# A change to a kernel

A Trainium2 kernel in raw Bass. Each change is traced through the code before it is run; then its result is given, and at the end why.

## The inputs

From the reference program:

~~~python
D_MODEL = 1024
BATCH = 1
SEQ = 512
DEPTH = 1
DEC_BATCH = 1
DEC_SEQ = 32
PAST_LEN = 512
CHUNK = 64
HEAD_DIM = 64
A_HEADS = 8
A_KV = 2
A_GROUP = A_HEADS // A_KV
WINDOW = 128
WIN_CHUNKS = WINDOW // CHUNK
BAND = (WIN_CHUNKS + 1) * CHUNK
B_HEADS = 8
B_KV = 2
B_GROUP = B_HEADS // B_KV
IDX_HEADS = 8
IDX_DIM = 64
TOPK_MAX = 256
Q_BLOCK = 128
N_BUCKETS = 32
MAX_DIST = 128
PLE_DIM = 256
N_GROUPS = 4
EXP_PER_GROUP = 8
N_EXPERTS = N_GROUPS * EXP_PER_GROUP
TOP_K_IN_GROUP = 2
D_EXPERT = 512
MOE_BLOCK = 128
EPS = 1e-6
ATTN_SCALE = HEAD_DIM ** -0.5
IDX_SCALE = IDX_DIM ** -0.5
IDX_HEAD_SCALE = IDX_HEADS ** -0.5
A_Q_W = A_HEADS * HEAD_DIM
A_KV_W = A_KV * HEAD_DIM
B_Q_W = B_HEADS * HEAD_DIM
B_KV_W = B_KV * HEAD_DIM
IDX_Q_W = IDX_HEADS * IDX_DIM
IN_WIDTHS = (A_Q_W, A_KV_W, A_KV_W, B_Q_W, B_KV_W, B_KV_W, IDX_Q_W, IDX_DIM, IDX_HEADS, D_MODEL, D_MODEL)
IN_SPLITS = tuple(int(v) for v in np.cumsum(IN_WIDTHS)[:-1])
IN_W = int(sum(IN_WIDTHS))
~~~

The reference program's inputs, by name, type and shape:

~~~text
x_prompt: float32 [1, 512, 1024]
x_sample: float32 [1, 32, 1024]
cache_win_k: float32 [1, 1, 128, 2, 64]
cache_win_v: float32 [1, 1, 128, 2, 64]
cache_k: float32 [1, 1, 512, 2, 64]
cache_v: float32 [1, 1, 512, 2, 64]
cache_idx_k: float32 [1, 1, 512, 64]
p_prompt: float32 [1, 1, 512, 256]
p_sample: float32 [1, 1, 32, 256]
rel_bias: float32 [32, 16]
g_attn: float32 [1, 1024]
w_in: float32 [1, 1024, 4168]
attn_sink: float32 [1, 8]
w_branch_a: float32 [1, 512, 1024]
w_branch_b: float32 [1, 512, 1024]
w_out: float32 [1, 1024, 1024]
g_ffn: float32 [1, 1024]
w_group: float32 [1, 1024, 4]
b_group: float32 [1, 4]
w_router: float32 [1, 1024, 32]
b_router: float32 [1, 32]
w_up: float32 [1, 32, 1024, 512]
w_gate: float32 [1, 32, 1024, 512]
w_down: float32 [1, 32, 512, 1024]
g_ple: float32 [1, 1024]
w_ple_gate: float32 [1, 1024, 1024]
w_ple: float32 [1, 256, 1024]
g_final: float32 [1024]
~~~

## The kernel

This version passes the check below. Parts that the changes do not touch are left out, as marked.

~~~python
from contextlib import ExitStack
import math
import numpy as np
import concourse.bass as bass
from concourse import mybir
F32 = mybir.dt.float32
BF16 = mybir.dt.bfloat16
F32R = mybir.dt.float32r
I32 = mybir.dt.int32
U32 = mybir.dt.uint32
ALU = mybir.AluOpType
ACT = mybir.ActivationFunctionType
AX = mybir.AxisListType.X
P = 128
D = 1024
KD = D // P
NP = 512
NS = 32
NT = NP + NS
HALF = NT // 2
FRONT = 2 * P
TILES = 5
# ... lines 23 to 41 left out
QW = 256
CHUNKS = 2 * D // QW
# ... lines 44 to 47 left out
IW_SCALE = HEADS ** -0.5 * HD ** -0.5
BLK = 64
MAIN = EXPERTS * BLK
OVER = 2 * NT // BLK
COLS = EXPERTS + OVER
PLACES = 3
# ... lines 54 to 59 stand in the diff
LOGITS_BANK = [6, 7, 6, 2, 4]
RANKS_BANK, RANKS = [3, 3, 3, 6, 6], 64
C_QA, C_KVA, C_QB, C_KVB, C_IQ, C_IK, C_GA, C_GB = 0, 512, 768, 1280, 1536, 2048, 2120, 3144
IKW = HD + HEADS
INPUTS = ['x_prompt', 'x_sample', 'cache_win_k', 'cache_win_v', 'cache_k', 'cache_v', 'cache_idx_k', 'p_prompt',
          'p_sample', 'rel_bias', 'g_attn', 'w_in', 'attn_sink', 'w_branch_a', 'w_branch_b', 'w_out', 'g_ffn',
          'w_group', 'b_group', 'w_router', 'b_router', 'w_up', 'w_gate', 'w_down', 'g_ple', 'w_ple_gate', 'w_ple',
          'g_final']
OUTPUTS = [('y_prompt', (1, NP, D)), ('y_sample', (1, NS, D)),
# ... lines 69 to 84 left out
class Use:
    def __init__(self, slot, fill, by, out, before):
        self.slot, self.fill, self.by, self.out, self.before = slot, fill, by, out, before
def ring(uses, slots):
    said, done, order = {}, {}, []
    for n, (name, by) in enumerate(uses):
        done[by] = done.get(by, 0) + 1
        before = (order[n - slots].by, order[n - slots].out) if n >= slots else None
# ... lines 93 to 97 left out
WIDE, WIDE_DONE = ring(
# ... lines 99 to 103 left out
NARROW, NARROW_DONE = ring(
# ... lines 105 to 139 left out
LAST, LAST_DONE = ring(
    [(('pT', 0), 'act'), (('pT', 1), 'act'), (('pp', 0), 'act'), (('pp', 1), 'act'), (('h3T', 0), 'dve'), (('pp', 2), 'act'),
     (('h3T', 4), 'dve'), (('gate', 0), 'act'), (('h3T', 1), 'dve'), (('pp', 4), 'act'), (('gate', 4), 'act'),
     (('h3T', 2), 'dve'), (('gate', 1), 'act'), (('h3T', 3), 'dve'), (('pp', 3), 'act'), (('gate', 2), 'act'),
     (('gate', 3), 'act')], 4)
# ... lines 145 to 156 left out
def _program(nc, A, ctx):
# ... lines 158 to 169 left out
    def rounded(v, stage="merge"):
        at = v.offset - v.offset // v.ap[0][0] * v.ap[0][0]
        for lo, hi, t in twins[(v.tensor.name, stage)]:
            if lo <= at < hi:
                return bass.AP(tensor=t, offset=v.offset // v.ap[0][0] * (hi - lo) + at - lo,
                               ap=[[hi - lo, v.ap[0][1]]] + [list(x) for x in v.ap[1:]])
    def sem(name):
        return ctx.enter_context(nc.semaphore(name))
    x_nat = sb("x_nat", [P, TILES, D])
    hT = sb("hT", [P, KD, PAD])
    xf = sb("xf", [P, TILES, D])
    g_fin = sb("g_fin", [P, D])
    ident = sb("ident", [P, P])
    identb = sb("identb", [P, P], BF16)
    before = sb("before", [P, P], BF16)
# ... lines 185 to 188 left out
    nrm = sb("nrm", [P, 44])
# ... lines 190 to 192 left out
    over_i = sb("over_i", [1, OVER + 1], I32)
# ... lines 194 to 198 left out
    for lo, hi in ((0, 24), (24, 32.5), (32.5, 56.5), (56.5, 65), (70.5, 78.5), (80, 97), (97.25, 114.25), (114.25, 139.25)):
        twin(arena, "merge", int(lo * 256), int(hi * 256))
    for lo, hi in ((0, 16), (16, 24), (24, 32), (32.5, 40.5), (40.5, 48.5), (48.5, 56.5), (68.5, 73), (80, 97), (97.25, 114.25)):
        twin(arena, "front", int(lo * 256), int(hi * 256))
    for lo, hi in ((0, 32), (80, 112)):
# ... lines 204 to 206 left out
        lo = int(kb * 256)
# ... lines 208 to 278 left out
        lo, hi = pool
# ... lines 280 to 328 left out
    sgl = [yg[t][:, 1, :] for t in range(TILES)]
    yo = [yg[t][:, 0, :] for t in range(TILES)]
# ... lines 331 to 333 left out
    w_pl = at(131.25, [2, D])
    pT = at(65, [2, NT])
# ... lines 336 to 339 left out
    ps = ctx.enter_context(nc.psum_tensor("ps", [P, 8, 512], F32))
    def wide(slot):
        return ps[:, 2 * slot:2 * slot + 2, :].rearrange("p b n -> p (b n)")
# ... lines 343 to 349 left out
    def banks(w, lo=0, hi=P):
# ... lines 351 to 385 left out
    xf_ready, sample_stored, turn_full, turn_out = (sem(n) for n in ["xf_ready", "sample_stored", "turn_full", "turn_out"])
# ... lines 387 to 390 left out
    picks_ready, slots_ready = sem("picks_ready"), sem("slots_ready")
# ... lines 392 to 403 left out
    gate_in, gate_done, half_full = sem("gate_in"), sem("gate_done"), sem("half_full")
    x3_ready, x3_squares, x3_rstd, x4_ready, x4_squares = (sem(n) for n in
        ["x3_ready", "x3_squares", "x3_rstd", "x4_ready", "x4_squares"])
    gathered = [sem(f"gathered{t}") for t in range(TILES)]
    last_full, last_out = sem("last_full"), {'dve': sem("last_out_dve"), 'act': sem("last_out_act")}
    yo_ready, y_stored = sem("yo_ready"), [sem("y_stored0"), sem("y_stored1")]
    w_in = A['w_in'][0].rearrange("(p c) n -> p c n", c=KD)
    def tok(t):
        return slice(t * P, t * P + ROWS[t])
    block = ctx.enter_context(nc.Block())
    @block.sync
    def _(sp):
        def load(dst, src, s):
            sp.dma_start(dst, src).then_inc(s, 16)
# ... lines 418 to 443 left out
        sp.wait_ge(wide_full, WIDE[('iq', 3)].fill)
        load(slab[0], w_in[:, :, C_QB:C_QB + 512], slab_in['qb'])
        sp.wait_ge(wide_full, WIDE[('ikT', 'p')].fill)
        load(slab_kva, w_in[:, :, C_KVA:C_KVA + 256], slab_in['kva'])
        sp.wait_ge(narrow_full, NARROW[('kva', 4)].fill)
        load(slab[1], w_in[:, :, C_QA:C_QA + 512], slab_in['qa'])
        sp.wait_ge(toep_out, 16)
        for br, dst in ((0, toep_a[:, :, 0:TW]), (1, toep_b[:, :, NP - TW:NP])):
# ... lines 452 to 458 left out
        def load_chunk(q):
            k, col = q % 2, q % 4 * QW
            load(c_gate[k], w_in[:, :, (C_GA, C_GB)[q // 4] + col:(C_GA, C_GB)[q // 4] + col + QW], chunk_in[k])
            for g in range(KV):
                load(c_br[k][g * HD:(g + 1) * HD], A[('w_branch_a', 'w_branch_b')[q // 4]][0].rearrange(
                    "(g h d) n -> g d h n", g=KV, h=HG)[g][:, :, col:col + QW], chunk_in[k])
        sp.wait_ge(wide_full, WIDE[('qa', 3)].fill)
# ... lines 466 to 468 left out
        def load_w_out(k):
            load(w_o[k], A['w_out'][0].rearrange("(c p) n -> p c n", p=P)[:, :, k * QW:(k + 1) * QW], w_o_in)
# ... lines 471 to 473 left out
        load(x_nat[:, 0:4, :], A['x_prompt'][0].rearrange("(t p) n -> p t n", p=P), x_again)
        load(x_nat[0:NS, 4, :], A['x_sample'][0], x_again)
        for q in range(2, CHUNKS):
            sp.wait_ge(late_full, LATE[('b' + 'ab'[(q - 2) // 4], (q - 2) % 4 * 2 + 1)].fill)
# ... lines 478 to 483 left out
        def load_dn(k, e):
            parts = len(w_dn[k])
            for h in range(parts):
                load(w_dn[k][h], A['w_down'][0, bass.ds(e, 1)].rearrange("e (p h c) n -> h p (e c) n", h=parts, p=P)[h], dn_in[k])
        sp.wait_ge(late_full, LATE[('bb', 7)].fill)
# ... lines 489 to 534 left out
        load(w_pl, A['w_ple'][0].rearrange("(c p) n -> p c n", p=P), w_pl_in)
        load(w_pg[:, 0:KD // 2], w_pg_d[:, 0:KD // 2], w_pg_in[0])
        sp.wait_ge(dn_done, EXPERTS)
        sp.wait_ge(slots_ready, 1)
        n_over = sp.value_load(over_i[0:1, OVER:OVER + 1], min_val=0, max_val=OVER)
        with sp.If(n_over > 0):
            sp.wait_ge(ov['table'], 2)
            with sp.Fori(0, n_over) as k:
                sp.wait_ge(ov['free'], k + 1)
                e = sp.value_load(over_i[0:1, bass.ds(k, 1)], min_val=0, max_val=EXPERTS - 1)
# ... lines 545 to 547 left out
        sp.wait_ge(ov['free'], n_over + 1)
        for s in range(2):
            sp.wait_ge(ye_stored[s], 16 * PAIRS)
        for t in LAST_ORDER:
            load(yg[t][0:ROWS[t]], ys.rearrange("(t k h) n -> t k (h n)", k=2, h=2)[tok(t)], gathered[t])
            if t == 4:
                load(w_pg[:, KD // 2:], w_pg_d[:, KD // 2:], w_pg_in[1])
        for i, t in enumerate(LAST_ORDER[:-1]):
# ... lines 556 to 565 stand in the diff
    def _(pool):
        n = [0]
        def link(ins):
            n[0] += 1
            ins.then_inc(pool_step, 1)
            pool.wait_ge(pool_step, n[0])
        link(pool.memset(ident[:, :], 0.0))
        link(pool.affine_select(out=ident[:, :], in_=ident[:, :], compare_op=ALU.not_equal, fill=1.0, base=0,
# ... lines 574 to 576 left out
        link(pool.affine_select(out=before[:, :], in_=onesb[:, :], compare_op=ALU.is_gt, fill=0.0, base=0,
                                pattern=[[1, P]], channel_multiplier=-1))
        link(pool.memset(nrm[:, 30:31], 1.0))
        pool.affine_select(out=nrm[:, 30:31], in_=nrm[:, 30:31], compare_op=ALU.is_ge, fill=0.0, base=-HEADS,
                           pattern=[[0, 1]], channel_multiplier=1).then_inc(consts_ready, 1)
        def store(dst, src):
            pool.dma_start(dst, src).then_inc(kv_stored, 16)
        def low_of(out, v, hi, stage="merge"):
            return pool.tensor_tensor(rounded(out, stage), v, rounded(hi, stage).bitcast(F32), ALU.subtract)
# ... lines 586 to 594 left out
        def low(v, hi, stage="merge"):
            return pool.tensor_tensor(rounded(v, stage), v, rounded(hi, stage).bitcast(F32), ALU.subtract)
        pool.wait_ge(sw_high, 2)
        low(slab_kva, kv_hi['a'], "front").then_inc(sw_split, 1)
        def query_weights_low(first, s, dst):
            for m in range(4):
                pool.wait_ge(sw_high, first + m)
                low(s[:, 0:4, m * P:(m + 1) * P], q_hi(dst, m, 0), "front")
                low(s[:, 4:8, m * P:(m + 1) * P], q_hi(dst, m, 1), "front").then_inc(sw_split, 1)
# ... lines 604 to 616 left out
        for q, dst in (('qb', qb), ('qa', qx)):
            for m in range(4):
                pool.wait_ge(wide_full, WIDE[(q, m)].fill)
                for h in (2 * m, 2 * m + 1):
                    lo = (1 - h // HG) * HD
                    link(pool.memset(dst[lo:lo + HD, plane(h), :], 0.0))
# ... lines 623 to 635 left out
        count(rt_step, [[1, OVER]], 0)
# ... lines 637 to 643 left out
        def gather(dst, of, s):
            pool.indirect_dma_start(dst, None, xn_d, bass.IndirectOffsetOnAxis(ap=of, axis=0), bounds_check=token_bound,
# ... lines 646 to 662 left out
        pool.wait_ge(slots_ready, 1)
        n_over = pool.value_load(over_i[0:1, OVER:OVER + 1], min_val=0, max_val=OVER)
# ... lines 665 to 675 left out
    def _(pe):
# ... lines 677 to 706 left out
        for m in range(4):
            slot = open_slot(WIDE, ('iq', m), wide_out)
            project(slot, lambda c: slab[0][:, c, m * P:(m + 1) * P], P, None, 0).then_inc(wide_full, 1)
        pe.wait_ge(slab_in['ikw'], 16)
        for t in range(TILES):
            slot = open_slot(NARROW, ('ikw', t), narrow_out)
            by_token(ps[:, 6 + slot, :], slab_ikw, IKW, t).then_inc(narrow_full, 1)
# ... lines 714 to 739 left out
        for br, s, c_k, kv_n in (('b', slab_kvb, cb_k, kv_b), ('a', slab_kva, None, kv_a)):
            pe.wait_ge(sw_split, 'ba'.index(br) + 1)
            for t in range(TILES):
                slot = open_slot(NARROW, ('kv' + br, t), narrow_out)
# ... lines 744 to 764 left out
        for n, (q, s, dst) in enumerate((('qb', slab[0], qb), ('qa', slab[1], qx))):
# ... lines 766 to 825 left out
        def weigh(u):
# ... lines 827 to 833 left out
            for k in range(tiles):
                m = min(P, n - k * P)
                for h in range(KV):
                    if b != 's':
                        v, rhs = kv_n[:, b + 1 - tiles + k, P:2 * P], pT_sb[k2][:, h, k].rearrange("p a n -> p (a n)")
                        cols = slice(j // 4 * 2 * P, (j // 4 + 1) * 2 * P)
                    else:
                        v, rhs = (c_v[k] if m == P else kv_n[0:m, 4, P:2 * P]), pT_s[k2][0:m, h, k]
                        cols = slice(0, P)
# ... lines 843 to 875 left out
        for q in range(CHUNKS):
            k, n = q % 2, q // 4
            br = 'ab'[n]
            for j in range(2):
                m, cols = q % 4 * 2 + j, slice(j * P, (j + 1) * P)
# ... lines 881 to 893 left out
                three(w, c_br_hi[k], c_br[k], cols, oT_hi[n], oT[n], 4).then_inc(late_full, 1)
# ... lines 895 to 994 left out
        def keep_busy(n):
            for _ in range(n):
                pe.matmul(ps[:, 2, :], ident[:, :], g_fin[:, 0:512], start=True, stop=True)
        keep_busy(3)
        pe.wait_ge(index_ready, 3)
        def rows_turned(k, lo=0, hi=KD):
            w = wide(0).rearrange("p (c t) -> p c t", c=KD)
            for c in range(lo, hi):
                mm = pe.transpose(w[:, c, :], xs[k][:, c:D:KD], ident[:, :])
# ... lines 1004 to 1006 left out
        def gate_up(s, k, col):
            for c in range(KD):
                for g in range(2):
                    mm = pe.matmul(ps[g * BLK:(g + 1) * BLK, 2 + s, :], xsT[:, c, col:col + BLK],
                                   expert_columns(k, slice(0, 2), c, g), start=c == 0, stop=c == KD - 1)
            return mm
        def half_of_expert(k, m, bank, col):
            for c in range(KD):
                for g in range(2):
                    mm = pe.matmul(ps[g * BLK:(g + 1) * BLK, bank, col:col + 256], xsT[:, c, BLK:2 * BLK],
                                   expert_columns(k, slice(m, m + 1), c, g), start=c == 0, stop=c == KD - 1)
# ... lines 1018 to 1046 left out
                pe.wait_ge(ye_free, p * 2 + (s + 1))
                down(s, k).then_inc(dn_done, 1)
        pe.wait_ge(xs_in[0], 16)
        rows_turned(0, 0, KD // 2).then_inc(turn_full, 1)
        rows_turned(0, KD // 2, KD).then_inc(xsT_full, 1)
        keep_busy(1)
# ... lines 1053 to 1058 stand in the diff
        gate_up(0, k, 0).then_inc(gu_done, 1)
        pe.wait_ge(hid_ready, p * 2 + 1)
        turn_hidden(0).then_inc(hidT_full, 1)
        pe.wait_ge(hidT_ready, p * 2 + 1)
        pe.wait_ge(dn_in[k], use * (16 * len(w_dn[k])))
        pe.wait_ge(ye_free, p * 2 + 1)
        down(0, k).then_inc(dn_done, 1)
        k, use = (EXPERTS - 1) % PLACES, (EXPERTS - 1) // PLACES + 1
        pe.wait_ge(gate_in, 16)
        half_of_expert(k, 0, 0, 0).then_inc(gate_done, 1)
        pe.wait_ge(gu_in[k], use * 32 + (32 * SLICES - 32 if k else 0) - 16)
        half_of_expert(k, 1, 3, 256).then_inc(gu_done, 1)
        pe.wait_ge(hid_ready, p * 2 + 2)
        turn_hidden(1).then_inc(hidT_full, 1)
        pe.wait_ge(hidT_ready, p * 2 + 2)
        pe.wait_ge(dn_in[k], use * (16 * len(w_dn[k])))
# ... lines 1075 to 1082 stand in the diff
                r = ROWS[j // 2]
                mm = pe.matmul(ps[0:BLK, 0, 0:OVER], ot_place[0:r, j, :], ot_col[0:r, j, :], start=j == 0, stop=j == 2 * TILES - 1)
            mm.then_inc(ov['turned'], 1)
            pe.wait_ge(ov['table'], 2)
            with pe.Fori(0, n_over) as k:
                pe.wait_ge(ov['xs_in'], k * 16 + 16)
# ... lines 1089 to 1098 left out
        for half, ts in enumerate(([0, 1, 2, 3], [4])):
            w = wide(open_slot(LAST, ('pT', half), last_out)).rearrange("p (c t) -> p c t", c=2)
            for c in range(2):
                for t in ts:
                    n = ROWS[t]
                    mm = pe.transpose(w[:, c, (t % 4) * P:(t % 4) * P + n], p_nat[0:n, t, c * P:(c + 1) * P], ident[0:n, 0:n])
# ... lines 1105 to 1114 stand in the diff
            pe.wait_ge(x3_ready, LAST_ORDER.index(t) + 1)
            n = ROWS[t]
# ... lines 1117 to 1126 stand in the diff
            w = wide(open_slot(LAST, ('gate', t), last_out))
            pe.wait_ge(h3_split, t + 1)
            for c in range(KD):
# ... lines 1130 to 1149 stand in the diff
        project_p(1)
        turn_third(0)
        project_p(2)
        turn_third(4)
        gate(0)
        turn_third(1)
        project_p(4)
        gate_sample()
        turn_third(2)
        gate(1)
# ... lines 1160 to 1166 stand in the diff
            u = plan[name]
            act.wait_ge(full, u.fill)
            return u.slot
        act.sem_inc(ye_free, 2)
        act.sem_inc(ov['free'], 1)
        act.wait_ge(nrm_set, 1)
        for t in (0, 1, 2, 4):
            act.wait_ge(x_in[t], 16)
            r = ROWS[t]
            act.activation(xf[0:r, t, :], x_nat[0:r, t, :], ACT.Square, accum_out=nrm[0:r, t:t + 1]).then_inc(squares, 1)
        act.wait_ge(rstd_ready, 1)
        for t in (0, 2, 4):
            r = ROWS[t]
            act.activation(xf[0:r, t, :], x_nat[0:r, t, :], ACT.Copy, scale=nrm[0:r, t:t + 1]).then_inc(xn_ready['act'], 1)
        def high(dst, src, stage="merge"):
            return act.activation(rounded(dst, stage), src, ACT.Copy)
# ... lines 1183 to 1187 left out
        for m in range(4):
            w = wide(close(WIDE, ('iq', m), wide_full))
            for k in range(2):
                lo = k * HD
                ins = act.activation(rounded(by_half(qx[lo:lo + HD, 2 * m + k, :]), "front"), banks(w, lo, lo + HD), ACT.Copy)
            ins.then_inc(q_high, 1)
        for i, (part, lo, cols) in enumerate((('p', 0, NP), ('s', NP, PAST + NS))):
            w = wide(close(WIDE, ('ikT', part), wide_full))
            act.activation(rounded(ik_hi[:, lo:lo + cols], "front"), w[:, 0:cols], ACT.Copy).then_inc(ik_high, 1)
        def query_weights_high(s, dst):
            for m in range(4):
                high(q_hi(dst, m, 0), s[:, 0:4, m * P:(m + 1) * P], "front")
                high(q_hi(dst, m, 1), s[:, 4:8, m * P:(m + 1) * P], "front").then_inc(sw_high, 1)
# ... lines 1201 to 1212 left out
        for br, dst, past in (('b', kbT, PAST), ('a', kaT, WIN)):
            kv_n = kv_b if br == 'b' else kv_a
            for t in range(TILES):
                slot = NARROW[('kv' + br, t)].slot
                act.wait_ge(narrow_full, NARROW[('kv' + br, t)].fill)
                act.activation(kv_n[0:ROWS[t], t, :], ps[0:ROWS[t], 6 + slot, 0:256], ACT.Copy)\
                    .then_inc(narrow_out['act'], 1)
            w = wide(close(WIDE, ('k' + br + 'T', 'p'), wide_full))
            act.activation(dst[:, 0:NP], w[:, 0:NP], ACT.Copy).then_inc(wide_out['act'], 1)
            w = wide(close(WIDE, ('k' + br + 'T', 's'), wide_full))
            act.activation(dst[:, NP:NP + past + NS], w[:, 0:past + NS], ACT.Copy).then_inc(wide_out['act'], 1)
# ... lines 1224 to 1228 left out
        for q, dst in (('qb', qb), ('qa', qx)):
            for m in range(4):
                w = wide(close(WIDE, (q, m), wide_full))
                for s in range(2):
                    h = 2 * m + s
                    g = h // HG
                    ins = act.activation(by_half(dst[g * HD:(g + 1) * HD, plane(h), :]), banks(w, s * HD, (s + 1) * HD),
                                         ACT.Copy, scale=-HD ** -0.5)
                ins.then_inc(wide_out['act'], 1)
        def copy_turned(u):
# ... lines 1239 to 1243 left out
            act.activation(pT_sb[k2][:, j % 2, 0:tiles, j // 2 % 2, :],
                           ps[:, 4 + u % 2, 0:tiles * P].rearrange("p (k n) -> p k n", n=P), ACT.Copy)\
                .then_inc(pt_out['act'], 1)
        def scale_weights(u):
# ... lines 1248 to 1250 left out
            act.activation(v, v, ACT.Copy, scale=stat[:, 3, GROUP_OF[u], j:j + 1]).then_inc(p_ready['act'], 1)
        act.wait_ge(consts_in, 16 * CONSTS)
        for u, (br, b, j) in enumerate(UNITS):
# ... lines 1254 to 1256 left out
            act.activation(v, v, ACT.Exp, bias=stat[:, 0, g, j:j + 1], scale=-1.0,
                           accum_out=stat[:, 1, g, j:j + 1]).then_inc(exp_done, 1)
# ... lines 1259 to 1262 left out
            if u in (12, 20):
                act.wait_ge(chunk_in[0], 48)
                half = slice((u - 12) // 2, (u - 12) // 2 + KD // 2)
# ... lines 1266 to 1282 left out
        def gate(q, j):
# ... lines 1284 to 1288 left out
            act.activation(sg[n % 2][:, FRONT:NT], w[:, 2 * FRONT:FRONT + NT], ACT.Sigmoid).then_inc(late_out['act'], 1)
# ... lines 1290 to 1296 left out
        for q in range(CHUNKS):
# ... lines 1298 to 1300 left out
            else:
                act.wait_ge(w_o_in, 64)
                act.wait_ge(late_full, LATE[('bb', 5)].fill)
# ... lines 1304 to 1319 left out
        def square(i):
            t, r = ROUTE[i], ROWS[ROUTE[i]]
            act.wait_ge(rows_added, i + 1)
            act.activation(xf[0:r, t, :], x_nat[0:r, t, :], ACT.Square, accum_out=nrm[0:r, 5 + t:6 + t]).then_inc(rows_squared, 1)
        def square_half(half):
            cols = slice(half * D // 2, (half + 1) * D // 2)
            act.wait_ge(rows_added, TILES + half)
            act.activation(xf[:, 3, cols], x_nat[:, 3, cols], ACT.Square, accum_out=nrm[:, 8 + 2 * half:9 + 2 * half])\
                .then_inc(rows_squared, 1)
        def scale(i):
            t, r = ROUTE[i], ROWS[ROUTE[i]]
            act.wait_ge(rows_rstd, i + 1)
            act.activation(xf[0:r, t, :], x_nat[0:r, t, :], ACT.Copy, scale=nrm[0:r, 5 + t:6 + t]).then_inc(xf_ready, 1)
            act.wait_ge(xf_ready, i + 1)
            act.dma_start(xn_d[tok(t)], xf[0:r, t, :]).then_inc(sample_stored if t == TILES - 1 else xn_stored, 16)
# ... lines 1335 to 1364 left out
        def pair(p, first=False):
            for s in range(2):
# ... lines 1367 to 1371 left out
                act.activation(ye[s], ps[:, 6 + s, :], ACT.Copy).then_inc(ye_free, 1)
# ... lines 1373 to 1379 left out
        for s in range(2):
# ... lines 1381 to 1387 left out
            act.activation(ye[s], ps[:, 6 + s, :], ACT.Copy).then_inc(ye_free, 1)
        act.wait_ge(slots_ready, 1)
        n_over = act.value_load(over_i[0:1, OVER:OVER + 1], min_val=0, max_val=OVER)
        with act.If(n_over > 0):
            with act.Fori(0, n_over) as k:
# ... lines 1393 to 1397 left out
                act.activation(ye[0], ps[:, 6, :], ACT.Copy).then_inc(ov['ye_ready'], 1)
        for half, (lo, cols) in enumerate(((0, NP), (NP, NS))):
            w = wide(close(LAST, ('pT', half), last_full)).rearrange("p (c t) -> p c t", c=2)
            act.activation(pT[:, :, lo:lo + cols], w[:, :, 0:cols], ACT.Copy).then_inc(last_out['act'], 1)
        def project_p(t):
            w = wide(close(LAST, ('pp', t), last_full))
            if t < TILES - 1:
                ins = act.activation(xf[:, t, :], w, ACT.Copy)
            else:
                ins = act.activation(pp_s, w[:, 0:QW], ACT.Copy)
            ins.then_inc(last_out['act'], 1)
        def gate_weights_high(c):
            act.wait_ge(w_pg_in[c // (KD // 2)], 16)
            act.activation(rounded(w_pg_hi[:, c, :], "gate"), w_pg[:, c, :], ACT.Copy, scale=gains[:, 2, c:c + 1])\
                .then_inc(w_pg_high, 1)
        def third_squares(i):
# ... lines 1414 to 1416 left out
            act.activation(yo[t][0:n, :], x_nat[0:n, t, :], ACT.Square, accum_out=nrm[0:n, 10 + i:11 + i])\
                .then_inc(x3_squares, 1)
        def third_high(t):
            if t >= 2:
                act.wait_ge(last_full, LAST[('gate', t - 2)].fill)
            w = wide(close(LAST, ('h3T', t), last_full)).rearrange("p (c t) -> p c t", c=KD)
            act.activation(rounded(h3_hi[t % 2], "gate"), w, ACT.Copy).then_inc(h3_high, 1)
        def squash(t):
            w = wide(close(LAST, ('gate', t), last_full))
            i = LAST_ORDER.index(t)
            act.wait_ge(x3_rstd, (1, 1, 2, 2, 3)[i])
            if t < TILES - 1:
                ins = act.activation(sgl[t], w, ACT.Sigmoid, scale=nrm[:, 10 + i:11 + i])
            else:
                ins = act.activation(sgl[t][:, 0:QW], w[:, 0:QW], ACT.Sigmoid, scale=nrm[:, 15:16])
            ins.then_inc(last_out['act'], 1)
        def fourth_squares(i):
            t = LAST_ORDER[i]
            n = ROWS[t]
            act.wait_ge(x4_ready, i + 1)
            act.activation(yo[t][0:n, :], x_nat[0:n, t, :], ACT.Square, accum_out=nrm[0:n, i:i + 1]).then_inc(x4_squares, 1)
# ... lines 1438 to 1459 left out
        squash(1)
        third_high(3)
        project_p(3)
        fourth_squares(2)
        squash(2)
# ... lines 1465 to 1479 stand in the diff
        def link(ins):
            n[0] += 1
            ins.then_inc(dve_step, 1)
            dve.wait_ge(dve_step, n[0])
        def close(plan, name, full):
            u = plan[name]
            dve.wait_ge(full, u.fill)
            return u.slot
        def rstd(r, col, done=None, n=1):
            v, y, z = nrm[0:r, col:col + n], nrm[0:r, 32:32 + n], nrm[0:r, 38:38 + n]
            if n == 1:
                link(dve.tensor_scalar(v, v, 0.5 / D, 0.5 * EPS, ALU.mult, ALU.add))
                link(dve.tensor_scalar(y.bitcast(I32), v.bitcast(I32), 1, None, ALU.arith_shift_right))
                link(dve.tensor_scalar(y.bitcast(I32), y.bitcast(I32), -1.0, float(0x5f3759df - (1 << 22) - (1 << 31)),
                                       ALU.mult, ALU.add))
                for k in range(3):
                    link(dve.scalar_tensor_tensor(z, y, y, v, ALU.mult, ALU.mult))
                    ins = dve.scalar_tensor_tensor(y if k < 2 else v, z, 1.5, y, ALU.subtract, ALU.mult)
                    if k == 2 and done is not None:
                        ins.then_inc(done, 1)
                    else:
                        link(ins)
                return v
            link(dve.tensor_scalar(v, v, 1.0 / D, EPS, ALU.mult, ALU.add))
            link(dve.tensor_scalar(y.bitcast(I32), v.bitcast(I32), 1, None, ALU.arith_shift_right))
            link(dve.tensor_scalar(y.bitcast(I32), y.bitcast(I32), -1.0, float(0x5f3759df), ALU.mult, ALU.add))
            for k in range(3):
                link(dve.tensor_tensor(z, y, y, ALU.mult))
                link(dve.tensor_tensor(z, z, v, ALU.mult))
                link(dve.tensor_scalar(z, z, -0.5, 1.5, ALU.mult, ALU.add))
                ins = dve.tensor_tensor(y if k < 2 else v, y, z, ALU.mult)
                if k == 2 and done is not None:
                    ins.then_inc(done, 1)
                else:
                    link(ins)
            return v
# ... lines 1516 to 1518 left out
        dve.memset(nrm[:, 43:44], 0.0)
        dve.memset(nrm[:, 11:12], 1.0)
        dve.memset(nrm[:, 4:5], 1.0).then_inc(nrm_set, 1)
        dve.wait_ge(x_in[3], 16)
        link(dve.tensor_tensor_reduce(xf[:, 3, :], x_nat[:, 3, :], x_nat[:, 3, :], 1.0, 0.0, ALU.mult, ALU.add,
                                      nrm[:, 3:4]))
        dve.wait_ge(squares, 4)
        rstd(P, 0, rstd_ready, TILES)
        dve.wait_ge(rstd_ready, 1)
        for t in (1, 3):
            dve.tensor_scalar(xf[:, t, :], x_nat[:, t, :], nrm[:, t:t + 1], None, ALU.mult).then_inc(xn_ready['dve'], 1)
# ... lines 1530 to 1536 left out
        link(dve.tensor_tensor(nrm[0:16, 31:32], tab[0:16, 0:1], nrm[0:16, 30:31], ALU.mult))
        dve.tensor_scalar(tab[0:16, :], tab[0:16, :], nrm[0:16, 31:32], -1.0, ALU.subtract, ALU.mult).then_inc(tabp_ready, 1)
        dve.memset(msk, 0.0)
        for m in range(4):
            w = wide(close(WIDE, ('iq', m), wide_full))
            dve.wait_ge(q_high, m + 1)
            for k in range(2):
                h, lo, other = 2 * m + k, k * HD, (1 - k) * HD
                ins = dve.tensor_tensor(rounded(by_half(qx[other:other + HD, h, :]), "front"), banks(w, lo, lo + HD),
                                        rounded(by_half(qx[lo:lo + HD, h, :]), "front").bitcast(F32), ALU.subtract)
            ins.then_inc(wide_out['dve'], 1)
        for t in range(TILES):
            r = ROWS[t]
            slot = close(NARROW, ('ikw', t), narrow_full)
            src = ps[0:r, 6 + slot, :]
# ... lines 1552 to 1554 left out
        for i, (part, lo, cols) in enumerate((('p', 0, NP), ('s', NP, PAST + NS))):
            w = wide(close(WIDE, ('ikT', part), wide_full))
            dve.wait_ge(ik_high, i + 1)
            dve.tensor_tensor(rounded(ikT[:, lo:lo + cols], "front"), w[:, 0:cols],
                              rounded(ik_hi[:, lo:lo + cols], "front").bitcast(F32), ALU.subtract).then_inc(wide_out['dve'], 1)
        dve.wait_ge(narrow_out['dve'], NARROW_DONE['dve'])
        for hh in range(HG):
            dve.tensor_copy(nrm[32 * hh:32 * hh + NS, 24:24 + KV], iw_n[0:NS, 4, hh:HEADS:HG])
        link(dve.tensor_reduce(ident_s, ident[:, :].rearrange("p (a n) -> p n a", a=HG), AX, ALU.add))
        k = 0
        for b in BLOCKS:
            rows, keys, sc = (P, PAST + NS, score_s) if b == 's' else block_score(b)
            for h in range(KV if b == 's' else HEADS):
                dve.wait_ge(wide_out['act'], WIDE[('dots', b, h)].out)
                a, wt = rl[0:rows, k % 3, 0:keys], (nrm[:, 24 + h:25 + h] if b == 's' else iw_n[:, b, h:h + 1])
                if h == 0:
                    dve.scalar_tensor_tensor(sc, a, wt, nrm[0:rows, 43:44].to_broadcast([rows, keys]), ALU.mult, ALU.add)\
                        .then_inc(relu_used, 1)
                else:
                    dve.scalar_tensor_tensor(sc, a, wt, sc, ALU.mult, ALU.add).then_inc(relu_used, 1)
# ... lines 1575 to 1685 left out
        def low(v, hi, stage="merge"):
            return dve.tensor_tensor(rounded(v, stage), v, rounded(hi, stage).bitcast(F32), ALU.subtract)
        def chunk_lows(q):
            k = q % 2
            for part, (v, hi) in enumerate(((c_gate[k], c_gate_hi[k]), (c_br[k], c_br_hi[k]))):
                dve.wait_ge(chunk_high, 2 * q + part + 1)
                low(v, hi).then_inc(chunk_split, 1)
        def merge(q, j):
# ... lines 1694 to 1702 left out
            else:
# ... lines 1704 to 1707 left out
                dve.tensor_tensor(mT_s[:, m, :], mT_s[:, m, :], v[:, NP:NT], ALU.add).then_inc(late_out['dve'], 1)
# ... lines 1709 to 1735 left out
        def add_rows(i, slot):
# ... lines 1737 to 1739 left out
            if t < TILES - 1:
                dve.tensor_tensor(x_nat[:, t, :], x_nat[:, t, :], w, ALU.add).then_inc(rows_added, 1)
            else:
# ... lines 1743 to 1745 left out
                dve.tensor_tensor(x_nat[0:NS, t, :], x_nat[0:NS, t, :], xf[0:NS, t, :], ALU.add).then_inc(rows_added, 1)
        def add_half(half):
            cols = slice(half * D // 2, (half + 1) * D // 2)
            dve.wait_ge((part_used, rows_full)[half], (1, TILES)[half])
            dve.tensor_tensor(x_nat[:, 3, cols], x_nat[:, 3, cols], wide(2)[:, cols], ALU.add).then_inc(rows_added, 1)
# ... lines 1751 to 1854 left out
        dve.tensor_copy(over_i[:, OVER:OVER + 1], rt_over[0:1]).then_inc(slots_ready, 1)
# ... lines 1856 to 1873 left out
        dve.wait_ge(slots_ready, 1)
        n_over = dve.value_load(over_i[0:1, OVER:OVER + 1], min_val=0, max_val=OVER)
# ... lines 1876 to 1880 left out
        with dve.If(n_over > 0):
# ... lines 1882 to 1901 left out
            after(dve.tensor_tensor(ot_ends, rt_step[0:1].unsqueeze(2).to_broadcast([1, OVER, EXPERTS]),
                                   ot_end[0:1].unsqueeze(1).to_broadcast([1, OVER, EXPERTS]), ALU.is_ge))
            after(dve.tensor_reduce(ot_exp, ot_ends, AX, ALU.add))
            after(dve.tensor_scalar(ot_exp, ot_exp, float(EXPERTS - 1), None, ALU.min))
            after(dve.tensor_copy(over_i[:, 0:OVER], ot_exp))
            dve.wait_ge(ov['turned'], 1)
            w17 = ps[0:BLK, 0, 0:OVER]
            after(dve.tensor_scalar(ot_ti[0:BLK], w17, -1.0, None, ALU.add))
            after(dve.tensor_scalar(gather_of[0:BLK, PAIRS:].bitcast(I32), ot_ti[0:BLK], 1, None, ALU.arith_shift_right))
            for h in range(2):
                after(dve.tensor_scalar(scatter_of[h * BLK:(h + 1) * BLK, EXPERTS:].bitcast(I32), w17, 2.0, float(h - 2),
                                       ALU.mult, ALU.add))
            dve.sem_inc(ov['table'], 1)
            with dve.Fori(0, n_over) as k:
# ... lines 1916 to 1924 left out
        def add_experts(t):
            r = ROWS[t]
            x = x_nat[0:r, t, :]
            dve.wait_ge(gathered[t], 16)
            link(dve.scalar_tensor_tensor(x, yg[t][0:r, 0, :], wts[0:r, t, 0:1], x, ALU.mult, ALU.add))
            dve.scalar_tensor_tensor(x, yg[t][0:r, 1, :], wts[0:r, t, 1:2], x, ALU.mult, ALU.add).then_inc(x3_ready, 1)
        def third_rstd(i, n):
            dve.wait_ge(x3_squares, i + n)
            v = rstd(P, 10 + i, None, n)
            if i == 0:
                for q in range(4):
                    ins = dve.tensor_copy(nrm[32 * q:32 * q + NS, 15:16], v[0:NS, 1:2])
                ins.then_inc(x3_rstd, 1)
            else:
                dve.sem_inc(x3_rstd, 1)
        def third_low(t):
            dve.wait_ge(h3_high, t + 1)
            w = wide(close(LAST, ('h3T', t), last_full)).rearrange("p (c t) -> p c t", c=KD)
            dve.tensor_tensor(rounded(h3_lo[t % 2], "gate"), w, rounded(h3_hi[t % 2], "gate").bitcast(F32), ALU.subtract)\
                .then_inc(h3_split, 1)
            dve.sem_inc(last_out['dve'], 1)
        def third_sample():
            w = wide(close(LAST, ('h3T', 4), last_full)).rearrange("p (c t) -> p c t", c=KD)
            dve.tensor_copy(h3_s, w[:, :, 0:NS]).then_inc(last_out['dve'], 1)
        def gate_weights_low(c):
            dve.wait_ge(w_pg_high, c + 1)
            dve.scalar_tensor_tensor(rounded(w_pg[:, c, :], "gate"), w_pg[:, c, :], gains[:, 2, c:c + 1],
                                     rounded(w_pg_hi[:, c, :], "gate").bitcast(F32), ALU.mult, ALU.subtract)\
                .then_inc(w_pg_split, 1)
        def fourth(t):
            dve.wait_ge(last_out['act'], LAST[('gate', t)].out)
            if t < TILES - 1:
                link(dve.tensor_tensor(sgl[t], sgl[t], xf[:, t, :], ALU.mult))
                dve.tensor_tensor(x_nat[:, t, :], x_nat[:, t, :], sgl[t], ALU.add).then_inc(x4_ready, 1)
            else:
                link(dve.tensor_tensor(sgl[t][:, 0:QW], sgl[t][:, 0:QW], pp_s, ALU.mult))
                for q in range(4):
                    ins = dve.tensor_copy(yo[t][0:NS, q * QW:(q + 1) * QW], sgl[t][32 * q:32 * q + NS, 0:QW])
                link(ins)
                dve.tensor_tensor(x_nat[0:NS, t, :], x_nat[0:NS, t, :], yo[t][0:NS, :], ALU.add).then_inc(x4_ready, 1)
        def finish(i):
            t = LAST_ORDER[i]
            r = ROWS[t]
            dve.wait_ge(x4_squares, i + 1)
            v = rstd(r, i)
            dve.scalar_tensor_tensor(yo[t][0:r, :], x_nat[0:r, t, :], v, g_fin[0:r, :], ALU.mult, ALU.mult)\
                .then_inc(yo_ready, 1)
# ... lines 1972 to 1990 left out
        fourth(4)
        third_rstd(4, 1)
        finish(1)
        third_low(3)
        fourth(1)
# ... lines 1996 to 2013 stand in the diff
    nc = bacc.Bacc("TRN2", target_bir_lowering=False, num_devices=1)
    arrays, A = {}, {}
    for name in INPUTS:
        a = np.ascontiguousarray(inputs[name])
        arrays[f"in_{name}"] = a
        A[name] = nc.dram_tensor(f"in_{name}", a.shape, mybir.dt.from_np(a.dtype), kind="ExternalInput").ap()
# ... lines 2020 to 2023 left out
        A[name] = nc.dram_tensor(f"out_{name}", shape, F32, kind="ExternalOutput").ap()
# ... lines 2025 to 2027 left out
~~~

## The check

Each version is built for the chip and then run in the instruction-level simulator with its race detector on. The run must end, and the outputs must be finite and agree with the reference within bounds. A version can fail by a data race, a semaphore race, a deadlock, NaN or inf, wrong values, a read of memory that it has not written, or a refusal by the build. The simulator fills memory that was never written with NaN and refuses most reads of bytes that still belong to an earlier tile. The race detector takes semaphore waits and drains, with what follows from them, as order. Queue order serves between TensorE's matmuls and transposes, except in the row-tile case below; on another engine it does not order a compute instruction's write after an earlier compute instruction's read, whatever the distance. It also counts as data races, when nothing orders them, two engines on one PSUM bank and 32-partition quadrant, reads included; two matmuls from different row tiles of one tiling mode into one bank and quadrant; and two Pool instructions in which different Q7 cores both read or both write the same 16 partitions, the cores being counted from each operand's start partition. A wait on an engine's compute instruction covers its earlier compute instructions. Most reads of SBUF or PSUM bytes last written under another tensor's name are refused, padding included.

## Change 1, to the kernel above

~~~diff
--- before.py
+++ after.py
@@ -54,6 +54,7 @@
 PAIRS = EXPERTS // 2
 BODY = 3
 BODIES = (PAIRS - 1) // BODY
+LAST_PARTS = [(0, 512), (512, 768), (768, D)]
 assert BODIES * BODY == PAIRS - 1 and 2 * BODY % PLACES == 0
 CONSTS = 6
 SLICES = 4
@@ -556,10 +557,8 @@
             sp.wait_ge(yo_ready, i + 1)
             dst = A['y_prompt'][0, t * P:(t + 1) * P, :] if t < 4 else A['y_sample'][0]
             sp.dma_start(dst, yo[t][0:ROWS[t], :]).then_inc(y_stored[i % 2], 16)
-        for h in range(2):
-            cols = slice(h * D // 2, (h + 1) * D // 2)
-            sp.wait_ge(yo_ready, TILES + h)
-            sp.dma_start(A['y_prompt'][0, 3 * P:4 * P, cols], yo[3][:, cols]).then_inc(y_stored[h], 16)
+        sp.wait_ge(yo_ready, TILES)
+        sp.dma_start(A['y_prompt'][0, 3 * P:4 * P, D // 2:], yo[3][:, D // 2:]).then_inc(y_stored[1], 16)
         sp.wait_ge(y_stored[0], 48)
         sp.wait_ge(y_stored[1], 48)
     @block.gpsimd
@@ -1053,6 +1052,8 @@
         with pe.Fori(0, BODIES) as i:
             for j in range(BODY):
                 pair(i, j, True)
+        pe.wait_ge(slots_ready, 1)
+        n_over = pe.value_load(over_i[0:1, OVER:OVER + 1], min_val=0, max_val=OVER)
         p, k, use = PAIRS - 1, (EXPERTS - 2) % PLACES, (EXPERTS - 2) // PLACES + 1
         pe.wait_ge(xsT_ready, p + 1)
         pe.wait_ge(gu_in[k], use * 32 + (32 * SLICES - 32 if k else 0))
@@ -1075,8 +1076,6 @@
         pe.wait_ge(ye_free, p * 2 + 2)
         down(1, k).then_inc(dn_done, 1)
         pe.wait_ge(ye_free, EXPERTS + 2)
-        pe.wait_ge(slots_ready, 1)
-        n_over = pe.value_load(over_i[0:1, OVER:OVER + 1], min_val=0, max_val=OVER)
         with pe.If(n_over > 0):
             pe.wait_ge(ov['table'], 1)
             for j in range(2 * TILES):
@@ -1105,10 +1104,11 @@
             mm.then_inc(last_full, 1)
         def project_p(t):
             w = wide(open_slot(LAST, ('pp', t), last_out))
-            for q in range(4):
-                dst = w[:, q * QW:(q + 1) * QW] if t < TILES - 1 else w[32 * q:32 * q + NS, 0:QW]
+            parts, n = (2, 512) if t < TILES - 1 else (4, QW)
+            for q in range(parts):
+                dst = w[:, q * n:(q + 1) * n] if t < TILES - 1 else w[32 * q:32 * q + NS, 0:QW]
                 for c in range(2):
-                    mm = pe.matmul(dst, pT[:, c, tok(t)], w_pl[:, c, q * QW:(q + 1) * QW], start=c == 0, stop=c == 1)
+                    mm = pe.matmul(dst, pT[:, c, tok(t)], w_pl[:, c, q * n:(q + 1) * n], start=c == 0, stop=c == 1)
             mm.then_inc(last_full, 1)
         def turn_third(t):
             w = wide(open_slot(LAST, ('h3T', t), last_out)).rearrange("p (c t) -> p c t", c=KD)
@@ -1117,10 +1117,11 @@
             for c in range(KD):
                 mm = pe.transpose(w[:, c, 0:n], x_nat[0:n, t, c:D:KD], ident[0:n, 0:n])
             mm.then_inc(last_full, 1)
-        def gate_part(w, t, c, half):
-            cols = slice(half * 512, (half + 1) * 512)
+        def gate_part(w, t, c, lo, hi, out=None):
+            cols = slice(lo, hi)
+            dst = w[:, cols] if out is None else out
             for k, (st, mv) in enumerate(((h3_hi[t % 2], w_pg_hi), (h3_hi[t % 2], w_pg), (h3_lo[t % 2], w_pg_hi))):
-                mm = pe.matmul(w[:, cols], rounded(st[:, c, :], "gate"), rounded(mv[:, c, cols], "gate"),
+                mm = pe.matmul(dst, rounded(st[:, c, :], "gate"), rounded(mv[:, c, cols], "gate"),
                                start=c == 0 and k == 0, stop=c == KD - 1 and k == 2)
             return mm
         def gate(t):
@@ -1130,20 +1131,20 @@
                 if t == 0:
                     pe.wait_ge(w_pg_split, c + 1)
                 for half in range(2):
-                    mm = gate_part(w, t, c, half)
+                    mm = gate_part(w, t, c, half * 512, (half + 1) * 512)
             mm.then_inc(last_full, 1)
         def gate_sample():
             w = wide(open_slot(LAST, ('gate', 4), last_out))
             pe.wait_ge(last_out['dve'], LAST[('h3T', 4)].out)
             quarters(w, h3_s, lambda q: (w_pg_hi[:, :, q * QW:(q + 1) * QW], w_pg[:, :, q * QW:(q + 1) * QW]),
                      "gate").then_inc(last_full, 1)
-        def gate_by_halves(t):
+        def gate_by_parts(t):
             w = wide(open_slot(LAST, ('gate', t), last_out))
             pe.wait_ge(h3_split, t + 1)
-            for half in range(2):
+            for n, (lo, hi) in enumerate(LAST_PARTS):
                 for c in range(KD):
-                    mm = gate_part(w, t, c, half)
-                mm.then_inc((half_full, last_full)[half], 1)
+                    mm = gate_part(w, t, c, lo, hi, wide(LAST[('h3T', 3)].slot)[:, 0:hi - lo] if hi == D else None)
+                mm.then_inc(last_full if hi == D else half_full, 1)
         pe.wait_ge(w_pl_in, 16)
         pe.wait_ge(last_out['act'], LAST[('pT', 1)].out)
         project_p(0)
@@ -1160,7 +1161,7 @@
         turn_third(3)
         project_p(3)
         gate(2)
-        gate_by_halves(3)
+        gate_by_parts(3)
     @block.scalar
     def _(act):
         def close(plan, name, full):
@@ -1465,15 +1466,24 @@
         fourth_squares(3)
         w = wide(LAST[('gate', 3)].slot)
         act.wait_ge(x3_rstd, 3)
-        for half in range(2):
-            act.wait_ge((half_full, last_full)[half], (1, LAST[('gate', 3)].fill)[half])
-            cols = slice(half * 512, (half + 1) * 512)
-            act.activation(sgl[3][:, cols], w[:, cols], ACT.Sigmoid, scale=nrm[:, 14:15]).then_inc(last_out['act'], 1)
-        for half in range(2):
-            cols = slice(half * 512, (half + 1) * 512)
-            act.wait_ge(x4_ready, TILES + half)
-            act.activation(yo[3][:, cols], x_nat[:, 3, cols], ACT.Square, accum_out=nrm[:, 4 + half:5 + half])\
+        def last_squares(n):
+            lo, hi = LAST_PARTS[n]
+            act.wait_ge(x4_ready, TILES + n)
+            act.activation(yo[3][:, lo:hi], x_nat[:, 3, lo:hi], ACT.Square, accum_out=nrm[:, 4 + n:5 + n])\
                 .then_inc(x4_squares, 1)
+        for n, (lo, hi) in enumerate(LAST_PARTS):
+            if hi == D:
+                act.wait_ge(last_full, LAST[('gate', 3)].fill)
+            else:
+                act.wait_ge(half_full, n + 1)
+            act.activation(sgl[3][:, lo:hi], wide(LAST[('h3T', 3)].slot)[:, 0:hi - lo] if hi == D else w[:, lo:hi], ACT.Sigmoid, scale=nrm[:, 14:15]).then_inc(last_out['act'], 1)
+            if n >= 1:
+                last_squares(n - 1)
+        last_squares(len(LAST_PARTS) - 1)
+        act.wait_ge(x3_rstd, 4)
+        act.activation(yo[3][:, 0:D // 2], sgl[3][:, 0:D // 2], ACT.Copy, scale=nrm[:, 7:8]).then_inc(xf_ready, 1)
+        act.wait_ge(xf_ready, TILES + 1)
+        act.dma_start(A['y_prompt'][0, 3 * P:4 * P, 0:D // 2], yo[3][:, 0:D // 2]).then_inc(y_stored[0], 16)
     @block.vector
     def _(dve):
         n = [0]
@@ -1996,18 +2006,18 @@
         finish(2)
         fourth(2)
         finish(3)
-        for half in range(2):
-            cols = slice(half * 512, (half + 1) * 512)
-            dve.wait_ge(last_out['act'], LAST[('gate', 3)].out + half)
-            link(dve.tensor_tensor(sgl[3][:, cols], sgl[3][:, cols], xf[:, 3, cols], ALU.mult))
-            dve.tensor_tensor(x_nat[:, 3, cols], x_nat[:, 3, cols], sgl[3][:, cols], ALU.add).then_inc(x4_ready, 1)
-        dve.wait_ge(x4_squares, TILES + 1)
-        link(dve.tensor_tensor(nrm[:, 4:5], nrm[:, 4:5], nrm[:, 5:6], ALU.add))
-        v = rstd(P, 4)
-        for half in range(2):
-            cols = slice(half * 512, (half + 1) * 512)
-            dve.scalar_tensor_tensor(yo[3][:, cols], x_nat[:, 3, cols], v, g_fin[:, cols], ALU.mult, ALU.mult)\
-                .then_inc(yo_ready, 1)
+        for part, (lo, hi) in enumerate(LAST_PARTS):
+            dve.wait_ge(last_out['act'], LAST[('gate', 3)].out + part)
+            link(dve.tensor_tensor(sgl[3][:, lo:hi], sgl[3][:, lo:hi], xf[:, 3, lo:hi], ALU.mult))
+            ins = dve.tensor_tensor(x_nat[:, 3, lo:hi], x_nat[:, 3, lo:hi], sgl[3][:, lo:hi], ALU.add)
+            ins.then_inc(x4_ready, 1)
+            dve.wait_ge(x4_ready, TILES + part)
+            dve.tensor_tensor(sgl[3][:, lo:hi], x_nat[:, 3, lo:hi], g_fin[:, lo:hi], ALU.mult)
+        dve.wait_ge(x4_squares, TILES - 1 + len(LAST_PARTS))
+        link(dve.tensor_reduce(nrm[:, 7:8], nrm[:, 4:4 + len(LAST_PARTS)], AX, ALU.add))
+        v = rstd(P, 7, x3_rstd)
+        dve.wait_ge(x3_rstd, 4)
+        dve.tensor_scalar(yo[3][:, D // 2:], sgl[3][:, D // 2:], v, None, ALU.mult).then_inc(yo_ready, 1)
 def kernel(**inputs):
     import concourse.bacc as bacc
     from concourse.bass_utils import run_bass_kernel_spmd
~~~

### Trace

1. Hunks in order.
 - New constant `LAST_PARTS = [(0,512),(512,768),(768,D)]`.
 - sync: the second half of tile 3 is stored from SP on `yo_ready` 5 into `y_stored[1]`; the first half moves to the ACT queue.
 - PE: the wait on `slots_ready` and the `n_over` load move ahead of the last pair.
 - `project_p`: 2 parts of 512 columns for full tiles, 4 of 256 for the sample.
 - `gate_part` takes `lo, hi, out`; `gate` follows.
 - `gate_by_parts`: three parts, the third in the slot of `('h3T', 3)`; `half_full` rises twice.
 - ACT tail: three sigmoids, three squares into `nrm` 4, 5, 6, a Copy scaled by `nrm` 7, `xf_ready`, a DMA.
 - DVE tail: three parts, an early product with `g_fin`, a reduce into `nrm` 7, `rstd` with `x3_rstd` as its signal, one scaled output.

2. Store counts. The SP loop over `LAST_ORDER[:-1]` has i = 0..3, so `y_stored[0]` gets 16 at i = 0 and 2, and `y_stored[1]` gets 16 at i = 1 and 3. The ACT DMA brings the first to 48 and the SP DMA brings the second to 48. Both final waits ask for 48, the full sum, so no partial mix of increments can meet them. `yo_ready` rises in `finish(0..3)` and once at the end: 5 = `TILES`. The two DMAs write disjoint DRAM columns, 0:512 and 512:1024.

3. Moved load on PE. `pe.wait_ge(slots_ready, 1)` stands directly before the load, and DVE's `tensor_copy(over_i[:, OVER:OVER + 1], ...)` carries that increment. Could waiting earlier close a cycle? DVE issues this increment at line 1855, before its `value_load` and overflow block, and before the last-stage code. Nothing printed makes it wait for the last pair. The later DVE write is `over_i[:, 0:OVER]`, other bytes. The value is used by `pe.If` and `pe.Fori` afterwards; only straight-line code sits between. Closed as far as printed.

4. `project_p`. For t < 4, q = 0 writes `w[:, 0:512]`, the first bank of the slot, and q = 1 writes `w[:, 512:1024]`, the second. Each is 512 fp32 = 2 KiB, one bank, the limit in the Trainium skill's PSUM page. The moving operand `w_pl[:, c, 0:512]` is 512 wide, also the maximum. Start clears the bits of one bank and the c = 1 matmul adds onto them. For t = 4, `n` is 256 and q runs to 3, as before. Together the columns cover 0..1023.

5. Slots of LAST. `before` takes `order[n - slots]`; the assignment line is left out, but with that relation use n shares the slot of use n-4. Indices: h3T3 is 13, pp3 is 14, gate2 is 15, gate3 is 16. So gate3 shares slot 0 with gate1 (12), and h3T3 holds slot 1, banks 2 and 3; pp3 and gate2 hold slots 2 and 3.
 Is slot 1 free when the third part writes it? PE has waited `h3_split` ≥ 4. That increment is on the DVE subtraction of `third_low(3)`, which reads this PSUM slot and itself follows `dve.wait_ge(h3_high, 4)`, after ACT's read. Both readers are done, and no later LAST use takes that slot. Free.

6. Bank collisions in the tail. Part 0 writes bank 0, part 1 bank 1 at columns 512:768, part 2 bank 2 at 0:256. ACT reads bank 0 after `half_full` 1, while PE writes bank 1; it reads bank 1 after `half_full` 2, while PE writes bank 2; it reads bank 2 after `last_full`. No bank has both engines at once. Had part 2 stayed in bank 1, it would have met ACT's read; the `out` argument avoids that. Each part's group runs c = 0..7, k = 0..2, with one start, alone in its bank. In `gate`, the two halves interleave in two separate banks, as before.

7. ACT/DVE handshake. Counting ACT uses of LAST gives gate3 `.out` = 12. DVE waits for 12, 13, 14, and ACT raises three times.
 - ACT n = 0: sigmoid 0:512, 12.
 - n = 1: sigmoid 512:768, 13; then `last_squares(0)` waits for `x4_ready` 5, which DVE part 0 gives after 12.
 - n = 2: sigmoid 768:1024, 14; then `last_squares(1)` waits for 6, given after 13.
 - Last: `last_squares(2)` waits for 7, given after 14.
 `x4_ready` has 4 from `fourth`, so 5, 6, 7 match. `x4_squares` is 4 + 3 = 7, and DVE waits for 5 - 1 + 3 = 7. No cycle.

8. DVE buffers. Within a part the product is linked, and the add carries `x4_ready`. `dve.wait_ge(x4_ready, TILES + part)` then orders the overwrite of `sgl[3][:, lo:hi]` after the add's read and makes `x_nat` current. ACT's square only reads `x_nat` alongside the DVE product, which also only reads it. The `g_fin` product has no increment of its own; who orders its readers? The final instruction of `rstd(P, 7, x3_rstd)` is a later DVE instruction, and a wait on it covers earlier ones. Both readers of `sgl[3]` wait for `x3_rstd` 4. Closed. The VectorE page's warning on a statistic used as a scalar by the next op is met by DVE's own wait for 4.

9. `x3_rstd` counts. `squash` waits (1,1,2,2,3), so the third-stage calls give three increments. The fourth comes only after `x4_squares` 7, which needs ACT past its wait for 3. No wait can be met by the wrong increment.

10. `nrm` columns. `finish` uses 0..3, ACT accumulates in 4, 5, 6, and the reduce reads `nrm[:, 4:7]` and writes 7. Scratch is 32 and 38. Columns 5..9 held second-stage values, read by ACT in `scale`, each followed by an `xf_ready` wait on ACT; DVE's write of 7 follows `x4_squares`, later on ACT. ACT's write of 6 follows `x4_ready`, later than DVE's second rstd. The live sigmoid scale is column 14, untouched. The n = 1 form starts negative and flips sign three times, so the result is positive.

11. `yo[3]`. Squares write it as scratch. ACT's Copy over 0:512 follows `x3_rstd` 4, itself after DVE's wait for all squares; DVE's `tensor_scalar` over 512:1024 follows the same waits. The halves are disjoint. Result: x·g·rstd for all 1024 columns, the old formula reassociated.

12. `xf_ready` wait for 6. It orders the ACT DMA after the Copy only if exactly five increments precede it. `scale(i)` raises it once and waits for i + 1. The calls are in left-out lines; fewer than five would hang here and more would race. The printed form, including `square_half` writing column 8 for tile 3 and `sample_stored`/`xn_stored` per tile, fits five calls. No printed line contradicts it.

13. Weighing. The riskiest new access is PE's write of the third part into the h3T3 slot, closed by `pe.wait_ge(h3_split, t + 1)`. What remains open is the unseen number of `scale` calls. The forecast is that the version passes.

Verdict before the run: it passes the check (chance of passing: 88 in 100).

### Result

The version passed the check. It also gave the right result on a Trainium2 chip.

## Why change 1 passed

A near version failed with a data race:

~~~text
PsumBankConflict: PSUM bank conflict (core 0): Activation READ(ps) and the earlier PE WRITE(ps) both use PSUM bank 1, partitions 0-31, and nothing orders them: the earlier instruction is PE instruction #4270 and engine Activation is only synchronized with PE instructions through #4251.
Prior Instruction I-4914 :  PE Matmult out=[dt.float32@ps_set+768:[[4096, 128], [1, 256]]] in=[dt.float32r@arena_65_gate_0_87_set+6912:[[8192, 128], [1, 256]], dt.float32r@hT_50_gate_0_67_set+1792:[[5120, 128], [1, 128]]] start_tensor_calc=False stop_tensor_calc=False tile_size=(128, 128) tile_position=(0, 0) 
[cut]
~~~

From that version to this one:

~~~diff
--- before.py
+++ after.py
@@ -1118,8 +1118,9 @@
                 mm = pe.transpose(w[:, c, 0:n], x_nat[0:n, t, c:D:KD], ident[0:n, 0:n])
             mm.then_inc(last_full, 1)
-        def gate_part(w, t, c, lo, hi):
+        def gate_part(w, t, c, lo, hi, out=None):
             cols = slice(lo, hi)
+            dst = w[:, cols] if out is None else out
             for k, (st, mv) in enumerate(((h3_hi[t % 2], w_pg_hi), (h3_hi[t % 2], w_pg), (h3_lo[t % 2], w_pg_hi))):
-                mm = pe.matmul(w[:, cols], rounded(st[:, c, :], "gate"), rounded(mv[:, c, cols], "gate"),
+                mm = pe.matmul(dst, rounded(st[:, c, :], "gate"), rounded(mv[:, c, cols], "gate"),
                                start=c == 0 and k == 0, stop=c == KD - 1 and k == 2)
             return mm
@@ -1143,5 +1144,5 @@
             for n, (lo, hi) in enumerate(LAST_PARTS):
                 for c in range(KD):
-                    mm = gate_part(w, t, c, lo, hi)
+                    mm = gate_part(w, t, c, lo, hi, wide(LAST[('h3T', 3)].slot)[:, 0:hi - lo] if hi == D else None)
                 mm.then_inc(last_full if hi == D else half_full, 1)
         pe.wait_ge(w_pl_in, 16)
@@ -1476,5 +1477,5 @@
             else:
                 act.wait_ge(half_full, n + 1)
-            act.activation(sgl[3][:, lo:hi], w[:, lo:hi], ACT.Sigmoid, scale=nrm[:, 14:15]).then_inc(last_out['act'], 1)
+            act.activation(sgl[3][:, lo:hi], wide(LAST[('h3T', 3)].slot)[:, 0:hi - lo] if hi == D else w[:, lo:hi], ACT.Sigmoid, scale=nrm[:, 14:15]).then_inc(last_out['act'], 1)
             if n >= 1:
                 last_squares(n - 1)
~~~

The likeliest break was the split of the second PSUM bank. With `LAST_PARTS`, columns 512:768 and 768:1024 of tile 3's gate both fall in bank 1 of slot 0. `half_full` rises after the 512:768 part, so ACT's sigmoid may read bank 1 while PE still runs the last part.

The near version wrote that part to `w[:, cols]`. Its message shows this: a matmul to `ps_set+768`, 256 wide, against an ACT read of bank 1, with PE instruction #4270 beyond the #4251 that ACT had synchronized with. The message does not print the ACT instruction; it is likely the sigmoid over `w[:, 512:768]`, released by `half_full` 2. Disjoint columns do not help. The deciding rule is in the message and in the Trainium skill's PSUM page: two engines must be ordered per bank and 32-partition quadrant.

Here the last part goes to `wide(LAST[('h3T', 3)].slot)[:, 0:hi - lo]`, in slot 1, and ACT's third sigmoid reads the same place after `last_full`. That slot is free: PE's `pe.wait_ge(h3_split, t + 1)` waits for DVE's subtraction, which follows `h3_high` 4, ACT's own read. None of the uses after `('h3T', 3)`, namely `('pp', 3)`, `('gate', 2)` and `('gate', 3)`, takes slot 1.

The trace in hindsight. The forecast was right, and by the real cause. Step 6 decided it: it named the collision in bank 1 that the near version met, and the `out` argument that avoids it. Step 5 closed the reuse of the borrowed slot. 

Step 5 took the slot relation from a left-out assignment; the message's offset 768 agrees with `('gate', 3)` in slot 0. Step 12 rested on unseen `scale` calls, and step 9 partly on unseen `third_rstd` calls. The pass supports five increments of `xf_ready` and three of `x3_rstd` before the last ones. It also settles for the checker step 3's doubt whether the earlier `slots_ready` wait could close a cycle.

To carry over. When a PSUM result is split so that a reader starts before the last part is written, check that no part read early shares its bank and 32-partition quadrant with a later part whose write nothing orders against the read, since disjoint columns of one bank and quadrant still collide. If a part moves to a borrowed bank, check that the writer waits for that bank's last readers and that no later use holds it.
